# A change to a kernel

A Trainium2 kernel in raw Bass. Each change is traced through the code before it is run; then its result is given, and at the end why.

## The inputs

From the reference program:

~~~python
D_MODEL = 1024
BATCH = 1
SEQ = 512
DEPTH = 1
N_HEADS = 8
HEAD_DIM = 64
ATT_WIDTH = N_HEADS * HEAD_DIM
PATTERNS = ((128, 1), (512, 4), (2048, 16))
SSM_GROUPS = 16
SSM_GROUP_CH = 16
SSM_WIDTH = SSM_GROUPS * SSM_GROUP_CH
SSM_STATE = 64
D_FF = 2048
CONV_W = 3
IN_WIDTH = 3 * ATT_WIDTH + SSM_WIDTH + 2 * D_MODEL
EPS = 1e-6
NEG_INF = -1e30
DEPTH_2 = 2
MIX_WIDTH = D_MODEL
ATTN_HEADS = 8
ATTN_HEAD_DIM = 64
ATTN_DIM = ATTN_HEADS * ATTN_HEAD_DIM
CONV_DIM = D_MODEL // 4
CONV_WIDTH = 3
POOL_WINDOWS = (2, 4, 8, 16)
N_POOL_GROUPS = len(POOL_WINDOWS)
POOL_DIM = D_MODEL // 4
POOL_GD = POOL_DIM // N_POOL_GROUPS
D_FF_2 = 2816
Q_BLOCK = 128
RMS_EPS = 1e-6
SPLIT_SIZES = (ATTN_DIM, ATTN_DIM, ATTN_DIM, CONV_DIM, CONV_DIM, CONV_DIM, POOL_DIM)
IN_PROJ_WIDTH = sum(SPLIT_SIZES)
SPLIT_POINTS = tuple(int(v) for v in np.cumsum(SPLIT_SIZES)[:-1])
_drawn_inputs = setup_inputs
def setup_inputs(seed=0):
    out = dict(first_inputs(seed))
    for name, value in second_inputs(seed + 1).items():
        if name != "x":
            out[name + "_2"] = value
    return out
def setup_inputs(seed=0):
    import zlib
    import numpy as np
    out = dict(_drawn_inputs(seed))
    spreads = {}
    factors = {'g_mix': 8.0,
     'b_gate': 8.0,
     'a_re': 64.0,
     'a_im': 60.408,
     'log_dt': 64.0,
     'b_re': 64.0,
     'b_im': 64.0,
     'c_re': 64.0,
     'c_im': 64.0,
     'b_glu': 8.0,
     'g_ffn': 6.137,
     'b_conv': 8.0}
    for name, (base, spread) in spreads.items():
        noise = np.random.default_rng([zlib.crc32(name.encode()), seed]).standard_normal(out[name].shape)
        drawn = base * np.exp(spread * noise) if base else spread * noise
        out[name] = __import__('jax').numpy.asarray(drawn.astype(out[name].dtype))
    for name, factor in factors.items():
        out[name] = (out[name] * factor).astype(out[name].dtype)
    return out
~~~

## The kernel

This version passes the check below. Parts that the changes do not touch are left out, as marked.

~~~python
from contextlib import ExitStack
import concourse.bass as bass
from concourse import mybir
F32 = mybir.dt.float32
F32R = mybir.dt.float32r
BF16 = mybir.dt.bfloat16
ALU = mybir.AluOpType
ACT = mybir.ActivationFunctionType
P = 128
T = 512
D = 1024
DC = D // P
# ... lines 13 to 15 left out
TB = T // P
# ... lines 17 to 20 left out
STRIDE = 4
CHUNKS = T // STRIDE
HALF1 = 8
HALF2 = 11
RING = HALF2 * P
IN1, MERGE1, OUT1 = 0, 15, 19
FFN1 = 22
FFN1_HALF = HALF1 + DC // 2
LAYER0 = FFN1 + 2 * FFN1_HALF
FIRST_OF_NORM = 1
# ... lines 31 to 35 left out
COLS = {}
# ... lines 37 to 45 left out
TABS = {}
# ... lines 47 to 53 left out
CONV_STEPS = 2
# ... lines 55 to 60 left out
class Steps:
    def __init__(self, eng, sem):
        self.eng, self.sem, self.at, self.calls = eng, sem, 0, 0
    def __call__(self, ins):
        ins.then_inc(self.sem, 1)
        self.at = self.at + 1
        self.calls += 1
        self.eng.wait_ge(self.sem, self.at)
    def enter(self, i, per_turn):
        start = self.at
        self.at = i * per_turn + start
        return start
def program(nc, d):
    ctx = ExitStack()
    with ctx:
        def sb(name, shape, dt=F32):
            return ctx.enter_context(nc.sbuf_tensor(name, shape, dt))
        def sem(name):
            return ctx.enter_context(nc.semaphore(name))
# ... lines 80 to 84 left out
        u_lo = sb("u_lo", [P, DC, T], F32R)
# ... lines 86 to 94 left out
        mod = sb("mod", [P, 48])
        amp = sb("amp", [P, 16])
        c_act = sb("c_act", [P, 8])
# ... lines 98 to 107 left out
        def slot(n, k=1):
            return arena[:, n * T:(n + k) * T]
# ... lines 110 to 112 left out
        sq, x_acc, std, ux = slots(0, 2), slot(2), slot(3), slots(4, 2)
# ... lines 114 to 133 left out
        def in_h(name, at, shape):
            return nc.alloc_sbuf_tensor_at(name, [P] + shape, F32, offset=h_at + at * T * 4)
        C_grown = in_h("C_grown", 0, [2, SSM_TILES, STRIDE + 1, 32])
        K_small = in_h("K_small", 5, [SSM_TILES, P])
        ada_in_h = in_h("ada_in_h", 5, [3, 2 * D])
# ... lines 139 to 142 left out
        ada_late = in_h("ada_late", 17, [2 * D])
        ada_in_u = nc.alloc_sbuf_tensor_at("ada_in_u", [P, 4, 2 * D], F32, offset=u_at)
# ... lines 145 to 147 left out
        within = f_all[:, 6 * T:8 * T].rearrange("p (i n) -> p i n", i=SSM_TILES)
        B_turn = slot(12, 4).rearrange("p (r i n) -> p r i n", r=2, i=SSM_TILES)
        B_grown = slot(8, 4).rearrange("p (r i m c) -> p r i m c", r=2, i=SSM_TILES, m=STRIDE)
# ... lines 151 to 158 stand in the diff
        unit_bank, stat_bank, score, mix, out_bank = banks[0:2], banks[2], banks[3:5], banks[5:7], banks[7]
        z_bank = banks[3:7]
        consts_loaded = sem("consts_loaded")
        x_loaded = sem("x_loaded")
        cols_loaded, masks_loaded = sem("cols_loaded"), sem("masks_loaded")
        ada_loaded = [sem(f"ada_loaded{i}") for i in range(DC)]
# ... lines 165 to 174 left out
        lo_ready = sem("lo_ready")
        unit_done = sem("unit_done")
        taken = [sem(f"taken{i}") for i in range(2)]
# ... lines 178 to 183 stand in the diff
        sq_ready = sem("sq_ready")
        sq_used = sem("sq_used")
        fsq_ready = sem("fsq_ready")
# ... lines 187 to 212 left out
        sig_ready, ym_done, merged_ready, mhi_ready, m_ready = (
            sem(n) for n in ("sig_ready", "ym_done", "merged_ready", "mhi_ready", "m_ready"))
# ... lines 215 to 222 left out
        vec_step, act_step = sem("vec_step"), sem("act_step")
# ... lines 224 to 226 left out
        def col(name, i=0, n=1):
            return cols[:, bass.ds(COLS[name][0] + i, n)]
        def tab(name, a=0, b=None):
            at, n = TABS[name]
            return tabs[:, at + a:at + (n if b is None else b)]
# ... lines 232 to 237 left out
        def ffn2(l, s, half=0):
# ... lines 239 to 247 left out
        def _(sp_eng):
            e = sp_eng
            e.dma_start(cols[:], d["cols"]).then_inc(cols_loaded, 16)
            def load(p, s, src, n):
                if not isinstance(p, int) or p > 0:
                    e.wait_ge(lo_ready, 2 * p + s - 1)
                e.dma_start(raw[:, s, 0:n], src).then_inc(raw_loaded[s], 16)
            def load_pairs(p0, w, first, pairs):
                n = w.shape[2]
                with e.Fori(0, pairs) as i:
                    for s in range(2):
                        load(p0 + i, s, w[bass.ds(first + 2 * i + s, 1), :, :].rearrange("a p n -> p (a n)"), n)
            for k in range(DC):
                e.dma_start(ada_first[k], d["w_ada"][k]).then_inc(ada_loaded[k], 16)
# ... lines 262 to 265 left out
                if k == 5:
                    for s in range(2):
                        load(0, s, d["w_in"][s], D)
# ... lines 269 to 273 left out
            load_pairs(1, d["w_in"], 2, 1)
            for s in range(2):
                e.wait_ge(taken[s], 2)
            for m in range(STRIDE):
# ... lines 278 to 280 left out
                if m == 1:
                    load_pairs(2, d["w_in"], 4, 1)
            load_pairs(3, d["w_in"], 6, 2)
            e.wait_ge(k_taken, 2)
            for m in range(STRIDE):
                at = 32 * (STRIDE - 1 - m)
                e.dma_start(within[32 * m:32 * m + 32, :, at:P], K_small[0:32, :, 0:P - at]).then_inc(within_loaded, 16)
            load_pairs(5, d["w_in"], 10, MERGE1 - 5)
            e.wait_ge(y_taken, 2)
            for n in range(STRIDE):
# ... lines 291 to 311 stand in the diff
                        e.wait_ge(first_done, 2 * (q - 1) + s + 1)
                    else:
                        e.wait_ge(merged_ready, DC)
                    e.dma_start(first_raw[:, s, :], w[first + s]).then_inc(first_loaded[s], 16)
            def turn_heads(l, j):
# ... lines 317 to 320 left out
                        e.wait_ge(taken[h], mix2(l) + 2 * j + 2)
                for src, out in ((q_st, q_turned), (k_st, k_turned)):
                    for h in range(2):
# ... lines 324 to 331 stand in the diff
            for l in range(LAYERS):
                for s in range(2):
                    for half in range(2):
                        n, p0 = 2 * (2 * l + s) + half, ffn2(l, s, half)
                        skip = 1 - half
                        load_pairs(p0 + skip, d["w_gate_up"], 2 * HALF2 * n + 2 * skip, HALF2 - skip)
                        load_pairs(p0 + HALF2, d["w_down2"], DC * n, DC // 2)
# ... lines 339 to 342 left out
                    if s == 0:
                        for n in range(1, MIX2_IN):
                            for h in range(2):
                                load(mix2(l) + n, h, d["w_in2"][2 * MIX2_IN * l + 2 * n + h], D)
                                if h == 0 and n in (2, 4, 6, 8):
                                    turn_heads(l, n // 2 - 1)
                        load_pairs(mix2(l) + MIX2_IN, d["w_out2"], DC * l, 2)
                        e.wait_ge(cat_ready, 4 * l + 4)
                        load_first(FIRST_OF_NORM + 3 * l + 2, d["w_gate_up"], 4 * HALF2 * (2 * l + 1))
                        load_pairs(mix2(l) + MIX2_IN + 2, d["w_out2"], DC * l + 4, DC // 2 - 2)
# ... lines 353 to 361 left out
        def _(e):
# ... lines 363 to 373 left out
            for l in range(LAYERS):
                for s in range(2):
                    for half in range(2):
                        p0, skip = ffn2(l, s, half), 1 - half
# ... lines 378 to 385 left out
        def _(e):
            def unit(p, s, hi, lo, ks, bank=None, first=0, before=None, signal=True, free=1):
                bank = unit_bank[s] if bank is None else bank
# ... lines 389 to 441 left out
            def norm(r):
# ... lines 443 to 448 left out
                token_sums(out_bank, 1, f_sq, 2).then_inc(sums_ready, 1)
# ... lines 450 to 485 left out
            def mixer2(l):
# ... lines 487 to 498 left out
                def head_pair(j):
                    J = HEAD_PAIRS * l + j
# ... lines 501 to 552 left out
                for m in range(2):
                    e.wait_ge(pool_in, 2 * l + m + 1)
                    e.matmul(score[m][:], pool_w[:, m, :], pooled[:, m, :], start=True, stop=True).then_inc(pool_done, 1)
# ... lines 556 to 559 left out
                        e.wait_ge(cat_ready, 4 * l + c - HEAD_PAIRS + 1)
                with e.Fori(0, DC // 2) as i:
                    unit(pm + MIX2_IN + i, 0, from_h, from_h_lo, EIGHT,
# ... lines 563 to 582 stand in the diff
                        e.wait_ge(x_added, c + 1)
# ... lines 584 to 590 stand in the diff
                for m in range(4):
                    t = 4 * n + m
                    mm = e.transpose(bank[:, m * P:(m + 1) * P],
                                     B_grown[:, t // SSM_TILES, t % SSM_TILES, :, :].rearrange("p m c -> p (m c)"),
                                     tab("ident"))
# ... lines 596 to 598 left out
            def inputs():
                e.wait_ge(B_ready, 4)
                e.wait_ge(us_chunked, 16 * 4 * STRIDE)
                for n, bank in enumerate((*score, *mix)):
                    for m in range(4):
                        i = 4 * (n % 2) + m
                        mm = e.matmul(bank[:, m * P:(m + 1) * P], B_turn[:, n // 2, i, :], us_chunk[:, i, :],
                                      start=True, stop=True)
                    mm.then_inc(bu_done, 1)
            def within_stride(n):
# ... lines 609 to 611 left out
                for m in range(4):
                    for part in range(2):
                        mm = e.matmul(stat_bank[0:32, m * P:(m + 1) * P], B_grown[:, part, 4 * n + m, 0, :],
# ... lines 615 to 617 left out
            def outputs(n):
# ... lines 619 to 622 left out
                for m in range(4):
                    i, at = 4 * n + m, m * P
# ... lines 625 to 658 left out
            for j in range(HEAD_PAIRS):
# ... lines 660 to 670 left out
                for n, (p, s) in enumerate(((1, 1), (2, 0), (2, 1), (3, 0))):
# ... lines 672 to 686 left out
            for m in range(2):
                for k in range(2):
                    mm = e.matmul(score[m][:], tab("w_glu", 256 * k + P * m, 256 * k + P * m + P),
                                  gelu_y[:, k, :], start=k == 0, stop=k == 1)
                mm.then_inc(glu_done, 1)
# ... lines 692 to 716 stand in the diff
            e.wait_ge(sq_ready, DC)
            token_sums(out_bank, 1, sq[:, 1, :], 2).then_inc(x1_sums, 1)
            keep_warm(4)
            e.wait_ge(x1_inverse, 1)
            for b in range(TB):
                mm = e.matmul(stat_bank[:, b * P:(b + 1) * P], inv_f[:, b:b + 1].broadcast_to([P, P]), tab("ident"),
# ... lines 723 to 727 left out
            for c in EIGHT:
                e.wait_ge(u1_full, c + 1)
                for s in range(2):
                    mm = e.matmul(score[s][:], first_raw[:, s, c * P:(c + 1) * P], u1[:, c, :], start=c == 0,
# ... lines 732 to 734 left out
            for half in range(2):
                p0 = FFN1 + half * FFN1_HALF
                if half == 0:
                    unit(p0 + 1, 0, from_u, from_u_lo, EIGHT, before=lambda c: e.wait_ge(u_ready, DC + c + 1))
                    in_unit(p0 + 1, 1)
# ... lines 740 to 745 stand in the diff
                for s_ffn in range(2):
                    k_norm = 2 * s_ffn
                    for half in range(2):
# ... lines 749 to 752 left out
                        with e.Fori(2 - 2 * half, HALF2) as i:
# ... lines 754 to 760 left out
        def _(e):
# ... lines 762 to 764 left out
            def refill(p, s, n=D):
# ... lines 766 to 768 left out
                e.activation(w_hi[:, s, 0:n], raw[:, s, 0:n], ACT.Copy).then_inc(hi_ready, 1)
            def square(q, c):
                if c >= 2:
                    e.wait_ge(sq_used, 1 + DC * q + c - 1)
                e.activation(sq[:, c % 2, :], x[:, c, :], ACT.Square).then_inc(sq_ready, 1)
            def token_root(out, src):
                e.activation(out, src, ACT.Sqrt, bias=eps[:], scale=1.0 / D).then_inc(root_ready, 1)
# ... lines 776 to 782 left out
            def norm(r, p, part, g):
# ... lines 784 to 798 left out
                for c in range(DC):
                    e.wait_ge(x_ready, DC * r + c + 1)
                    e.activation(u_all[:, c, :], x[:, c, :], ACT.Identity,
                                 scale=col("norm_g", 2 * r * DC + c)).then_inc(u_full, 1)
                    e.wait_ge(u_full, DC * r + c + 1)
                    e.activation(u_hi[:, c, :], u_all[:, c, :], ACT.Copy).then_inc(uhi_ready, 1)
# ... lines 805 to 810 left out
                e.activation(rstd[:], mix[1][:], ACT.Copy).then_inc(rstd_ready, 1)
            def post_gain(r):
                table, at = (cols, COLS["norm_g"][0]) if r % 3 == 2 else (half_g, 0)
                return lambda c: table[:, bass.ds(at + (2 * r - 1) * DC + c, 1)]
            def root():
                e.activation(std, stat_bank[:], ACT.Sqrt, bias=eps[:], scale=1.0 / D).then_inc(std_ready, 1)
            def shifted(n, shift):
                e.wait_ge(mod_ready, n + 1)
                for c in range(DC):
                    e.wait_ge(ux_ready, DC * n + c + 1)
                    e.activation(u_hi[:, c, :], ux[:, c % 2, :], ACT.Identity,
                                 bias=mod[:, shift + c:shift + c + 1]).then_inc(uhi_ready, 1)
            e.wait_ge(cols_loaded, 16)
            e.activation(c_act[:], col("c", 0, 8), ACT.Silu).then_inc(cact_ready, 1)
            e.activation(co[:, 0, :], col("log_dt", 0, 8), ACT.Exp).then_inc(ssm_act, 1)
            e.wait_ge(ssm_vec, 1)
            e.activation(co[:, 3, :], co[:, 1, :], ACT.Exp)
            e.activation(co[:, 7, :], co[:, 5, :], ACT.Sin)
            e.activation(co[:, 8, :], co[:, 6, :], ACT.Sin).then_inc(ssm_act, 1)
            e.wait_ge(x_loaded, 16)
# ... lines 831 to 844 stand in the diff
                e.activation(slot(12 + n), bank[:], ACT.Copy).then_inc(B_ready, 1)
            for s in range(2):
                refill(IN1 + 1, s)
                e.activation(us[:, s, :].rearrange("p (s k) -> p s k", s=STRIDE),
                             unit_bank[s].rearrange("p (k s) -> p s k", s=STRIDE), ACT.Copy).then_inc(taken[s], 1)
            def stage_q():
                e.activation(q_st, unit_bank[0][:], ACT.Copy, scale=-ATT_SCALE).then_inc(taken[0], 1)
            refill(in_pair(0, 1), 0)
            stage_q()
            def gate(s, g):
                settled()
                e.activation(gates[:, bass.ds(g, 1), :].rearrange("p a t -> p (a t)"), unit_bank[s][:],
                             ACT.Identity, bias=col("b_gate", g)).then_inc(taken[s], 1)
            def take_out(j):
                e.wait_ge(pv_done, j + 1)
                e.activation(h_hi[:, 7 + j, :], out_bank[:], ACT.Copy).then_inc(ohi_ready, 1)
            def heads(j):
# ... lines 862 to 875 left out
                e.activation(k_st, unit_bank[1][:], ACT.Copy).then_inc(taken[1], 1)
                if j:
                    take_out(j - 1)
                else:
                    for n, bank in enumerate((*score, *mix)):
                        e.wait_ge(bu_done, n + 1)
                        e.activation(f[:, n, :], bank[:], ACT.Copy).then_inc(bu_ready, 1)
                refill(in_pair(j, 2), 0)
                e.activation(vT_st, unit_bank[0][:], ACT.Copy).then_inc(taken[0], 1)
                for n, (p, s) in enumerate(((2, 1), (3, 0), (3, 1), (4, 0))):
# ... lines 886 to 894 left out
                    if j == 0 and n < 2:
                        e.wait_ge(k_done, n + 1)
                        e.activation(K_small[0:32, 4 * n:4 * n + 4, :].rearrange("p i n -> p (i n)"),
                                     stat_bank[0:32, :], ACT.Copy).then_inc(k_taken, 1)
                    if last and n in (1, 2):
                        e.wait_ge(y_done, n)
                        e.activation(y_chunk[:, 4 * n - 4:4 * n, :].rearrange("p i k -> p (i k)"), stat_bank[:],
                                     ACT.Copy).then_inc(y_taken, 1)
# ... lines 903 to 910 left out
            refill(MERGE1, 0, 6 * P)
            gate(0, 3 * HEAD_PAIRS + 2)
            for m in range(2):
                e.wait_ge(glu_done, m + 1)
                e.activation(glu_s[:, m, :], score[m][:], ACT.Sigmoid, bias=col("b_glu", m)).then_inc(glu_ready, 1)
            for m in range(2):
                e.wait_ge(yy_ready, m + 1)
                e.activation(h_hi[:, 5 + m, :].rearrange("p (k s) -> p k s", s=STRIDE),
                             ssm_y[:, m, :].rearrange("p (s k) -> p k s", s=STRIDE), ACT.Copy).then_inc(yhi_ready, 1)
            refill(MERGE1, 1, 6 * P)
            gate(1, 3 * HEAD_PAIRS + 3)
            by_branch = gates.rearrange("p (g c) t -> p g c t", g=2)
            def merge(i, n):
                for s in range(2):
                    g = by_branch[:, :, bass.ds(2 * i + s, 1), :].rearrange("p g a t -> p g (a t)")
                    settled()
                    e.activation(g, g, ACT.Sigmoid).then_inc(sig_ready, 1)
                for s in range(2):
                    refill(MERGE1 + i + 1, s, n)
# ... lines 930 to 940 stand in the diff
                        refill(p0 + c // 2 + 1, c % 2)
# ... lines 942 to 948 stand in the diff
            squares_along(0, OUT1, DC - 1)
            e.wait_ge(x1_summed, 1)
            e.activation(root_f, f_sum, ACT.Sqrt, bias=eps[:], scale=1.0 / D).then_inc(x1_root, 1)
            e.wait_ge(mod_ready, 2)
            for c in range(DC):
                e.wait_ge(ux_ready, DC + c + 1)
                e.activation(u1[:, c, :], ux[:, c % 2, :], ACT.Identity,
                             bias=mod[:, 24 + c:25 + c]).then_inc(u1_full, 1)
                e.wait_ge(u1_full, c + 1)
                e.activation(u_hi[:, c, :], u1[:, c, :], ACT.Copy).then_inc(uhi_ready, 1)
                if c == 1:
                    refill(FFN1 + 1, 1)
            e.preload_act_table_set("silu_and_others")
            for half in range(2):
                p0 = FFN1 + half * FFN1_HALF
                def hidden1(i, first=False):
                    banks = score if first else unit_bank
                    if not first:
                        refill(p0 + i + 1, 0)
                    if first:
                        e.wait_ge(first_done, 1)
                    else:
                        e.wait_ge(unit_done, 2 * (p0 + i) + 1)
                    e.wait_ge(prep_ready, 2)
                    e.activation(a_pad[:, 2:T + 2], banks[0][:], ACT.Copy).then_inc(first_taken if first else taken[0], 1)
                    e.wait_ge(conv_ready, HALF1 * half + i + 1)
                    e.activation(ffn_s, ffn_u, ACT.Silu).then_inc(silu_ready, 1)
                    if first:
                        e.wait_ge(first_taken, 2)
                    else:
                        refill(p0 + i + 1, 1)
                        e.wait_ge(taken[1], p0 + i + 2)
                        settled()
                    e.activation(h_hi[:, bass.ds(i, 1), :].rearrange("p a t -> p (a t)"), ffn_h,
                                 ACT.Copy).then_inc(hhi_ready, 1)
# ... lines 984 to 993 left out
            for l in range(LAYERS):
                for s_ffn in range(2):
                    e.preload_act_table_set("silu_and_others")
                    r = 3 * l + 2 * s_ffn + 1
                    for half in range(2):
                        p0 = ffn2(l, s_ffn, half)
                        h0 = 16 + 44 * l + 22 * s_ffn + HALF2 * half
                        def hidden(i, n, ahead=True):
# ... lines 1002 to 1011 left out
                            e.activation(h_hi[:, bass.ds(i, 1), :].rearrange("p a t -> p (a t)"), ffn_h,
                                         ACT.Copy).then_inc(hhi_ready, 1)
# ... lines 1014 to 1032 left out
                    for j in range(HEAD_PAIRS):
                        J = HEAD_PAIRS * l + j
                        def sizes(h):
                            at = 16 * J + 2 * TB * h
# ... lines 1037 to 1041 left out
                        def logs(h):
                            at = 16 * J + 2 * TB * h
                            for n in range(TB):
                                az = softp[:, TB - 1 - n, 0:(n + 1) * P]
                                e.wait_ge(act_step, at + n + 1)
                                e.activation(az, az, ACT.Exp, scale=-1.0).then_inc(act_step, 1)
                            for n in range(TB):
                                az = softp[:, TB - 1 - n, 0:(n + 1) * P]
                                e.wait_ge(act_step, at + TB + n + 1)
# ... lines 1051 to 1072 left out
                        e.activation(h_hi[:, j, :], out_bank[:], ACT.Copy).then_inc(ohi2_ready, 1)
                    for m in range(2):
                        e.wait_ge(conv2_ready, 2 * l + m + 1)
                        e.activation(h_hi[:, 4 + m, :], cx[:, 2 + m, :], ACT.Copy).then_inc(chi_ready, 1)
                    for m in range(2):
                        e.wait_ge(pool_done, 2 * l + m + 1)
                        settled()
                        e.activation(h_hi[:, 6 + m, :], score[m][:], ACT.Identity,
                                     scale=col("pool_scale", 2 * l + m)).then_inc(phi_ready, 1)
# ... lines 1082 to 1085 left out
        def _(e):
# ... lines 1087 to 1092 left out
            def flat(ap):
                return ap.rearrange("p a t -> p (a t)")
# ... lines 1095 to 1170 left out
            def grow(out, n, re, im, conj):
# ... lines 1172 to 1175 left out
                p1, p2 = (arena[:, at * T:at * T + 128 * n].rearrange("p (i m c) -> p i m c", i=SSM_TILES, m=n)
                          for at in (21, 23))
# ... lines 1178 to 1188 left out
            grow(B_grown, STRIDE, b_bar[:, 0, :, :], b_bar[:, 1, :, :], False)
            e.sem_inc(B_padded, 1)
            e.wait_ge(masks_loaded, 16)
# ... lines 1192 to 1206 stand in the diff
                for c in range(DC):
                    if c >= 2:
                        e.wait_ge(u_ready, DC * n + c - 1)
# ... lines 1210 to 1214 left out
            def shift_lo(n, c, shift):
                e.wait_ge(uhi_ready, DC * n + c + 1)
                e.scalar_tensor_tensor(u_lo[:, c, :], ux[:, c % 2, :], mod[:, shift + c:shift + c + 1],
# ... lines 1218 to 1273 left out
            def split_out(j):
                e.wait_ge(ohi_ready, j + 1)
                e.tensor_tensor(h_lo[:, j, :], out_bank[:], as32(h_hi[:, 7 + j, :]), ALU.subtract).then_inc(o_taken, 1)
            def heads(j):
# ... lines 1278 to 1291 left out
                def take_probs(n):
# ... lines 1293 to 1296 left out
                    e.tensor_copy(pT(h, b).rearrange("p i t -> p (i t)"), mix[h][:, 0:(b + 1) * P]).then_inc(
# ... lines 1298 to 1306 left out
                e.tensor_copy(v_nat.rearrange("p i d -> p (i d)"), out_bank[:]).then_inc(v_ready, 1)
# ... lines 1308 to 1323 left out
            for m in range(2):
                e.scalar_tensor_tensor(ssm_y[:, m, :], us[:, m, :], col("d_skip", m), y_raw[:, m, :], ALU.mult,
# ... lines 1326 to 1337 left out
            for i in range(DC // 2):
                for s in range(2):
                    p, c = MERGE1 + i, 2 * i + s
                    g_att = flat(gates[:, bass.ds(c, 1), :])
# ... lines 1342 to 1372 stand in the diff
            e.tensor_reduce(f_sum, out_bank[:, 0:2 * TB].rearrange("p (b n) -> p b n", n=2),
                            mybir.AxisListType.X, ALU.add).then_inc(x1_summed, 1)
            e.wait_ge(x1_root, 1)
            e.reciprocal(inv_f, root_f).then_inc(x1_inverse, 1)
            e.wait_ge(x1_spread, 1)
            for c in range(DC):
                if c >= 2:
                    e.wait_ge(u1_full, c - 1)
                e.scalar_tensor_tensor(ux[:, c % 2, :], x[:, c, :], amp[:, 8 + c:9 + c], stat_bank[:], ALU.mult,
                                       ALU.mult).then_inc(ux_ready, 1)
            for c in range(DC):
                e.wait_ge(uhi_ready, DC + c + 1)
                e.tensor_tensor(u_lo[:, c, :], u1[:, c, :], as32(u_hi[:, c, :]), ALU.subtract).then_inc(u_ready, 1)
            step(e.memset(a_pad[:, 0:2], 0.0))
            e.sem_inc(prep_ready, 1)
            for half in range(2):
                p0 = FFN1 + half * FFN1_HALF
                def hidden1(i, first=False):
                    c = HALF1 * half + i
                    if first:
                        e.wait_ge(first_taken, 1)
                    else:
                        e.wait_ge(taken[0], p0 + i + 2)
                        settled()
                    step(e.tensor_scalar(ffn_u, a_pad[:, 2:T + 2], col("w_conv", c), col("b_conv", c),
                                         ALU.mult, ALU.add))
                    step(e.scalar_tensor_tensor(ffn_u, a_pad[:, 1:T + 1], col("w_conv", 16 + c), ffn_u,
                                                ALU.mult, ALU.add))
                    e.scalar_tensor_tensor(ffn_u, a_pad[:, 0:T], col("w_conv", 32 + c), ffn_u,
                                           ALU.mult, ALU.add).then_inc(conv_ready, 1)
                    e.wait_ge(silu_ready, c + 1)
                    if first:
                        e.wait_ge(first_done, 2)
                        e.tensor_tensor(ffn_h, score[1][:], ffn_s, ALU.mult).then_inc(first_taken, 1)
                    else:
                        e.wait_ge(unit_done, 2 * (p0 + i) + 2)
                        e.tensor_tensor(ffn_h, unit_bank[1][:], ffn_s, ALU.mult).then_inc(taken[1], 1)
                    e.wait_ge(hhi_ready, c + 1)
                    e.tensor_tensor(flat(h_lo[:, bass.ds(i, 1), :]), ffn_h, as32(flat(h_hi[:, bass.ds(i, 1), :])),
# ... lines 1412 to 1424 stand in the diff
                if ahead:
                    e.memset(gf_acc, 0.0)
                if crossed:
                    e.memset(cross_acc, 0.0)
                start, calls = step.at, step.calls
                def row(ap, c):
                    return flat(ap[:, bass.ds(c, 1), :])
# ... lines 1432 to 1434 left out
                def add_cross(p, s, c):
                    e.wait_ge(taken[s], p + 2)
                    settled()
                    step(e.scalar_tensor_tensor(cross, row(x, c), g(c), row(f, c), ALU.mult, ALU.mult))
# ... lines 1439 to 1500 left out
            def take_new(p, s, c):
                settled()
                e.tensor_copy(flat(f[:, bass.ds(c, 1), :]), unit_bank[s][:]).then_inc(taken[s], 1)
# ... lines 1504 to 1506 left out
            def post_gain(r):
                table, at = (cols, COLS["norm_g"][0]) if r % 3 == 2 else (half_g, 0)
# ... lines 1509 to 1520 left out
            for l in range(LAYERS):
# ... lines 1522 to 1526 left out
                for s_ffn in range(2):
                    r = 3 * l + 2 * s_ffn + 1
                    for half in range(2):
                        p0 = ffn2(l, s_ffn, half)
                        h0 = 16 + 44 * l + 22 * s_ffn + HALF2 * half
                        def hidden(i, first=False):
                            p, banks = p0 + i, score if first else unit_bank
                            done, at = (first_done, 2 * (FIRST_OF_NORM + r - 1)) if first else (unit_done, 2 * p)
                            e.wait_ge(done, at + 1)
                            g = e.tensor_tensor(ffn_g, banks[0][:], rstd[:], ALU.mult)
                            g.then_inc(first_taken if first else taken[0], 1)
                            e.wait_ge(done, at + 2)
# ... lines 1539 to 1547 left out
                            e.tensor_tensor(flat(h_lo[:, bass.ds(i, 1), :]), ffn_h,
                                            as32(flat(h_hi[:, bass.ds(i, 1), :])), ALU.subtract).then_inc(h_ready, 1)
# ... lines 1550 to 1596 left out
                    def split_out(j):
                        e.wait_ge(ohi2_ready, HEAD_PAIRS * l + j + 1)
                        e.tensor_tensor(h_lo[:, j, :], out_bank[:], as32(h_hi[:, j, :]), ALU.subtract).then_inc(o2_taken, 1)
                    def head_pair(j):
                        J = HEAD_PAIRS * l + j
# ... lines 1602 to 1640 left out
                        e.tensor_copy(v_nat.rearrange("p i d -> p (i d)"), out_bank[:]).then_inc(v2_ready, 1)
# ... lines 1642 to 1661 left out
                    e.tensor_tensor(k_st, score[1][:], rstd[:], ALU.mult).then_inc(first_taken, 1)
# ... lines 1663 to 1683 left out
def _layout(a):
# ... lines 1685 to 1691 left out
    row, colm = np.arange(P)[:, None], np.arange(P)[None, :]
# ... lines 1693 to 1730 left out
    out["w_merge"] = np.concatenate([_tiles(lead["w_proj_ssm"]), _tiles(lead["w_proj_att"])], axis=2)
    out["w_out"] = _tiles(lead["w_out"])
    up = _tiles(lead["w_up"]).reshape(2, 16, P, D)
# ... lines 1734 to 1763 left out
~~~

## The check

Each version is built for the chip and then run in the instruction-level simulator with its race detector on. The run must end, and the outputs must be finite and agree with the reference within bounds. A version can fail by a data race, a semaphore race, a deadlock, NaN or inf, wrong values, a read of memory that it has not written, or a refusal by the build. The simulator fills memory that was never written with NaN and refuses most reads of bytes that still belong to an earlier tile.

## Change 1, to the kernel above

~~~diff
--- before.py
+++ after.py
@@ -151,8 +151,10 @@
         b_bar = slot(25)[:, 0:2 * SSM_TILES * SSM_CH].rearrange("p (r i c) -> p r i c", r=2, i=SSM_TILES)
         ada_in_f = f.rearrange("p (n c) t -> p n (c t)", c=4)
         ada_first = [ada_in_u[:, n, :] for n in range(4)] + [ada_in_h[:, n, :] for n in range(3)] + [slot(12, 4)]
-        ada_rest = [ada_in_f[:, 0, :], ada_in_f[:, 1, :], ada_late[:]]
-        ada_row = [slot(20), slot(21), slot(20)]
+        ada_gate = f.rearrange("p (n c) t -> p n (c t)", c=2)
+        ada_shift = [ada_late[:], ada_in_f[:, 0, :], ada_in_f[:, 1, :]]
+        ada_row = slot(20)
+        gate_sum, shift_sum, gate2_sum = slot(20, 2), slot(18, 4), slot(24, 2)
         x_sq = slots(0, 8)
         banks = [ctx.enter_context(nc.psum_tensor(n, [P, T], F32)) for n in
                  ("unit_bank0", "unit_bank1", "stat_bank", "score0", "score1", "mix0", "mix1", "out_bank")]
@@ -178,6 +180,7 @@
         cact_ready = sem("cact_ready")
         ada_used = sem("ada_used")
         row_ready, mod_turned = sem("row_ready"), sem("mod_turned")
+        ada_added = sem("ada_added")
         x_squared, x_added = sem("x_squared"), sem("x_added")
         mod_ready = sem("mod_ready")
         prep_ready = sem("prep_ready")
@@ -291,21 +294,29 @@
                 for q in range(4):
                     e.dma_start(by_step(y_raw[32 * q:32 * q + 32], n),
                                 head_of(y_chunk[32 * n:32 * n + 32], q)).then_inc(y_loaded, 16)
-            def load_ada(n):
-                if n >= 3:
-                    e.wait_ge(ada_used, DC + n - 2)
-                else:
+            def load_ada_gate(k, loaded):
+                if k >= 4:
+                    e.wait_ge(ada_added, loaded + 2 * (k - 3))
+                row = k if loaded == 0 else DC + 3 * k + 2
+                e.dma_start(ada_gate[:, k % 4, :], d["w_ada_rows"][row]).then_inc(ada_loaded[k], 16)
+            def load_ada_shift(k):
+                if k == 1 or k == 2:
+                    e.wait_ge(ada_added, 2 * DC)
+                if k >= 3:
+                    e.wait_ge(ada_added, 2 * DC + 4 * (k - 2))
+                for h in range(2):
+                    e.dma_start(ada_shift[k % 3][:, h * D:(h + 1) * D], d["w_ada_rows"][DC + 3 * k + h]).then_inc(
+                        ada_loaded[k], 16)
+            for c in range(DC):
+                load(MERGE1 + c // 2, c % 2, d["w_merge"][c], 6 * P)
+                if c == 0:
                     e.wait_ge(y_ready, 2)
-                k = n % DC
-                for h, a in enumerate((DC + 3 * k + 1, DC + 3 * k + 2) if n >= DC else (k, DC + 3 * k)):
-                    e.dma_start(ada_rest[n % 3][:, h * D:(h + 1) * D], d["w_ada_rows"][a]).then_inc(ada_loaded[k], 16)
-            for u in range(2 * DC):
-                w, p = (d["w_merge"], MERGE1) if u < DC else (d["w_out"], OUT1)
-                load(p + u % DC // 2, u % 2, w[u % DC], w.shape[2])
-                if u == 0:
-                    load_ada(0)
-                if u < 2 * DC - 1:
-                    load_ada(u + 1)
+                    load_ada_gate(0, 0)
+                if c < DC - 1:
+                    load_ada_gate(c + 1, 0)
+            for c in range(DC):
+                load(OUT1 + c // 2, c % 2, d["w_out"][c], D)
+                load_ada_shift(c)
             def load_first(q, w, first):
                 for s in range(2):
                     if q:
@@ -324,8 +335,17 @@
                         e.dma_start(out[HD * h:HD * h + HD, :], src[HD - HD * h:P - HD * h, :]).then_inc(qk_turned, 16)
             load_first(0, d["w_up"], 0)
             for half in range(2):
-                skip = 1 - half
-                load_pairs(FFN1 + half * FFN1_HALF + skip, d["w_up"], 2 * (HALF1 * half + skip), HALF1 - skip)
+                if half == 0:
+                    load_pairs(FFN1 + 1, d["w_up"], 2, 1)
+                    e.wait_ge(ada_added, 6 * DC)
+                    for k in range(4):
+                        load_ada_gate(k, 6 * DC)
+                    load_pairs(FFN1 + 2, d["w_up"], 4, 4)
+                    for k in range(4, DC):
+                        load_ada_gate(k, 6 * DC)
+                    load_pairs(FFN1 + 6, d["w_up"], 12, HALF1 - 6)
+                else:
+                    load_pairs(FFN1 + FFN1_HALF, d["w_up"], 2 * HALF1, HALF1)
                 load_pairs(FFN1 + half * FFN1_HALF + HALF1, d["w_down"], DC * half, DC // 2)
                 if half == 0:
                     load_first(FIRST_OF_NORM, d["w_gate_up"], 0)
@@ -563,20 +583,26 @@
                          before=cat_chunk)
                     unit(pm + MIX2_IN + i, 1, from_h, from_h_lo, EIGHT)
                 norm(3 * l + 2)
-            def ada_part(m, k, src, bank):
-                e.wait_ge(ada_loaded[k], 16 + 32 * m)
+            def ada_part(k, src, bank):
+                e.wait_ge(ada_loaded[k], 16)
                 for q in range(4):
                     mm = e.matmul(bank[32 * q:32 * q + 32, :], c_act[:, k:k + 1].broadcast_to([P, 32]),
                                   src[:, q * T:(q + 1) * T], start=k == 0, stop=k == DC - 1)
                 mm.then_inc(ada_used, 1)
-            def turn_ada(m, bank):
-                e.wait_ge(row_ready, m + 1)
+            def turn_ada(bank):
+                e.wait_ge(row_ready, 1)
                 for b in range(TB):
-                    mm = e.transpose(bank[:, b * P:(b + 1) * P], ada_row[m][:, b * P:(b + 1) * P], tab("ident"))
+                    mm = e.transpose(bank[:, b * P:(b + 1) * P], ada_row[:, b * P:(b + 1) * P], tab("ident"))
+                mm.then_inc(mod_turned, 1)
+            def reduce_ada(bank, added, src, n):
+                e.wait_ge(ada_added, added)
+                for c in range(n):
+                    mm = e.matmul(bank[:, c:c + 1], src[:, c * P:(c + 1) * P], tab("ones", 0, 1), start=True,
+                                  stop=True)
                 mm.then_inc(mod_turned, 1)
             e.wait_ge(cact_ready, 1)
             for k in EIGHT:
-                ada_part(0, k, ada_first[k], out_bank)
+                ada_part(k, ada_first[k], out_bank)
                 if k in (2, 3):
                     e.wait_ge(masks_loaded, 16)
                     for c in (2 * k - 4, 2 * k - 3):
@@ -584,7 +610,7 @@
                         mm = e.matmul(stat_bank[:], tab("ones"), x_sq[:, 2 * c, :], start=c == 0, stop=c == 3)
                     if k == 3:
                         mm.then_inc(sq_used, 1)
-            turn_ada(0, score[0])
+            turn_ada(score[0])
             e.wait_ge(row_ready, 1)
             e.wait_ge(B_padded, 1)
             for n, bank in enumerate((score[1], mix[0], mix[1], out_bank)):
@@ -692,25 +718,18 @@
             in_unit(in_pair(HEAD_PAIRS, 1), 1)
             e.wait_ge(y_split, 2)
             e.wait_ge(o_taken, HEAD_PAIRS + 1)
-            def ada_rest_part(n):
-                ada_part(1 + n // DC, n % DC, ada_rest[n % 3], mix[n // DC])
             for c in EIGHT:
                 p, s = MERGE1 + c // 2, c % 2
                 unit(p, s, lambda k: h_hi[:, 5 + k, :], lambda k: h_lo[:, 4 + k, :], range(2),
                      bank=score[s], signal="first")
                 unit(p, s, lambda k: h_hi[:, 7 + k, :], lambda k: h_lo[:, k, :], range(4), first=2,
                      signal="last")
-                ada_rest_part(c)
             for c in EIGHT:
                 unit(OUT1 + c // 2, c % 2, from_u, from_u_lo, EIGHT,
                      before=(lambda k: e.wait_ge(m_ready, k + 1)) if c == 0 else None)
                 if c == 0:
-                    turn_ada(1, out_bank)
-                if c == 0:
-                    ada_rest_part(DC)
-                if c < DC - 1:
-                    ada_rest_part(DC + 1 + c)
-            turn_ada(2, mix[0])
+                    reduce_ada(out_bank, 2 * DC, gate_sum, DC)
+            reduce_ada(score[0], 6 * DC, shift_sum, 2 * DC)
             e.wait_ge(sq_used, 1 + DC - 1)
             token_sums(out_bank, 0, x_acc, 2)
             keep_warm(3)
@@ -740,6 +759,8 @@
                 with e.Fori(2 - 2 * half, HALF1) as i:
                     in_unit(p0 + i, 0)
                     in_unit(p0 + i, 1)
+                if half == 0:
+                    reduce_ada(out_bank, 8 * DC, gate2_sum, DC)
                 down(p0 + HALF1, HALF1 * half, HALF1)
             norm(0)
             for l in range(LAYERS):
@@ -831,14 +852,14 @@
             e.wait_ge(prep_ready, 1)
             for c in range(DC):
                 e.activation(x_sq[:, c, :], x[:, c, :], ACT.Square).then_inc(x_squared, 1)
-            def take_row(m, bank):
-                e.wait_ge(ada_used, DC * (m + 1))
-                e.activation(ada_row[m], bank[:], ACT.Copy).then_inc(row_ready, 1)
+            def take_row():
+                e.wait_ge(ada_used, DC)
+                e.activation(ada_row, out_bank[:], ACT.Copy).then_inc(row_ready, 1)
             e.wait_ge(sq_used, 1)
             root()
             for s in range(2):
                 refill(0, s)
-            take_row(0, out_bank)
+            take_row()
             shifted(0, 0)
             for n, bank in enumerate((score[1], mix[0], mix[1], out_bank)):
                 e.wait_ge(B_turned, n + 1)
@@ -930,11 +951,10 @@
                     e.wait_ge(merged_ready, 2 * i + s + 1)
                     settled()
                     e.activation(u_hi[:, bass.ds(2 * i + s, 1), :].rearrange("p a t -> p (a t)"),
-                                 slot(22 + s), ACT.Copy).then_inc(mhi_ready, 1)
+                                 out_bank[:], ACT.Copy).then_inc(mhi_ready, 1)
             with e.Fori(0, DC // 2 - 1) as i:
                 merge(i, 6 * P)
             merge(DC // 2 - 1, D)
-            take_row(1, mix[0])
             def squares_along(q, p0, refills):
                 for c in range(DC):
                     if c < refills:
@@ -942,7 +962,6 @@
                     if c:
                         e.wait_ge(taken[(c - 1) % 2], p0 + (c - 1) // 2 + 2)
                         square(q, c - 1)
-                take_row(2, mix[1])
                 e.wait_ge(taken[1], p0 + DC // 2 + 1)
                 square(q, DC - 1)
             e.preload_act_table_set("sqrt_and_others")
@@ -1192,15 +1211,26 @@
             e.tensor_scalar(mask_b[:], tab("strict"), 1e30, -1e30, ALU.mult, ALU.add)
             def by_row(ap):
                 return ap.rearrange("p (q b) -> p q b", b=TB)
-            def take_mod(m, bank):
+            def add_ada(k, loaded, added, src, halves, total):
+                e.wait_ge(ada_loaded[k], loaded)
+                if k:
+                    e.wait_ge(ada_added, added + len(halves) * k)
+                for q, bank in enumerate(halves):
+                    w = src[:, q * T:(q + 1) * T]
+                    out = total[:, q * T:(q + 1) * T] if k == DC - 1 else bank[:]
+                    if k:
+                        e.scalar_tensor_tensor(out, w, c_act[:, k:k + 1], bank[:], ALU.mult, ALU.add).then_inc(ada_added, 1)
+                    else:
+                        e.tensor_scalar(out, w, c_act[:, 0:1], None, ALU.mult).then_inc(ada_added, 1)
+            def take_reduced(m, bank, at, n):
                 e.wait_ge(mod_turned, m + 1)
-                step(e.tensor_tensor(by_row(mod[:, 16 * m:16 * m + 16]),
-                                     bank.rearrange("p (b q r) -> p q b r", b=TB, q=4)[:, :, :, 0],
-                                     by_row(col("b_ada", 16 * m, 16)), ALU.add))
+                step(e.tensor_tensor(mod[:, at:at + n], bank[:, 0:n], col("b_ada", at, n), ALU.add))
             def amplify(n, g_name, scale):
                 step(e.scalar_tensor_tensor(amp[:, 8 * n:8 * n + 8], mod[:, scale:scale + 8], 1.0,
                                             col(g_name, 0, 8), ALU.add, ALU.mult))
-            take_mod(0, score[0])
+            e.wait_ge(mod_turned, 1)
+            step(e.tensor_tensor(by_row(mod[:, 0:16]), score[0].rearrange("p (b q r) -> p q b r", b=TB, q=4)[:, :, :, 0],
+                                 by_row(col("b_ada", 0, 16)), ALU.add))
             amplify(0, "g_mix", 8)
             e.sem_inc(mod_ready, 1)
             def modulate(n, shift):
@@ -1342,31 +1372,34 @@
                     g_ssm = flat(gates[:, bass.ds(c + DC, 1), :])
                     e.wait_ge(sig_ready, c + 1)
                     e.wait_ge(unit_done, 2 * p + s + 1)
-                    step(e.tensor_tensor(slot(24), score[s][:], g_ssm, ALU.mult))
+                    step(e.tensor_tensor(stat_bank[:], score[s][:], g_ssm, ALU.mult))
                     e.tensor_tensor(slot(25), unit_bank[s][:], g_att, ALU.mult).then_inc(taken[s], 1)
                     e.wait_ge(taken[s], p + 2)
-                    e.tensor_tensor(slot(22 + s), slot(24), slot(25), ALU.add).then_inc(merged_ready, 1)
+                    e.tensor_tensor(out_bank[:], stat_bank[:], slot(25), ALU.add).then_inc(merged_ready, 1)
+                    add_ada(c, 32, 0, ada_gate[:, c % 4, :], mix, gate_sum)
                     e.wait_ge(mhi_ready, c + 1)
-                    e.tensor_tensor(flat(u_lo[:, bass.ds(c, 1), :]), slot(22 + s),
+                    e.tensor_tensor(flat(u_lo[:, bass.ds(c, 1), :]), out_bank[:],
                                     as32(flat(u_hi[:, bass.ds(c, 1), :])), ALU.subtract).then_inc(m_ready, 1)
-            take_mod(1, out_bank)
+            take_reduced(1, out_bank, 16, DC)
             def take_update(p, s, c, gate):
                 xc = flat(x[:, bass.ds(c, 1), :])
                 e.wait_ge(unit_done, 2 * p + s + 1)
                 e.scalar_tensor_tensor(xc, unit_bank[s][:], mod[:, bass.ds(gate + c, 1)], xc, ALU.mult,
                                        ALU.add).then_inc(taken[s], 1)
-            step(e.memset(x_acc, 0.0))
+            step(e.memset(stat_bank[:], 0.0))
             for k in range(DC):
+                add_ada(k, 64, 2 * DC, ada_shift[k % 3], (*score, *mix), shift_sum)
                 take_update(OUT1 + k // 2, k % 2, k, 16)
                 if k:
                     e.wait_ge(sq_ready, k)
-                    step(e.tensor_tensor(x_acc, x_acc, sq[:, (k - 1) % 2, :], ALU.add))
+                    step(e.tensor_tensor(x_acc if k == DC - 1 else stat_bank[:], stat_bank[:], sq[:, (k - 1) % 2, :],
+                                         ALU.add))
                     e.sem_inc(sq_used, 1)
             def gated_update(p0, gate):
                 with e.Fori(0, DC // 2) as i:
                     for s in range(2):
                         take_update(p0 + i, s, 2 * i + s, gate)
-            take_mod(2, mix[0])
+            take_reduced(2, score[0], 24, 2 * DC)
             amplify(1, "g_ffn", 32)
             e.sem_inc(mod_ready, 1)
             e.wait_ge(x1_sums, 1)
@@ -1412,13 +1445,18 @@
                                     ALU.subtract).then_inc(h_ready, 1)
                 if half == 0:
                     hidden1(0, True)
-                skip = 1 - half
-                with e.Fori(skip, HALF1) as i:
-                    start = step.enter(i - skip if skip else i, CONV_STEPS)
-                    hidden1(i)
-                step.at = start + (HALF1 - skip) * CONV_STEPS
                 if half == 0:
+                    for i in range(1, HALF1):
+                        add_ada(i - 1, 80, 6 * DC, ada_gate[:, (i - 1) % 4, :], mix, gate2_sum)
+                        hidden1(i)
+                    add_ada(DC - 1, 80, 6 * DC, ada_gate[:, 3, :], mix, gate2_sum)
+                    take_reduced(3, out_bank, 40, DC)
                     gated_update(p0 + HALF1, 40)
+                else:
+                    with e.Fori(0, HALF1) as i:
+                        start = step.enter(i, CONV_STEPS)
+                        hidden1(i)
+                    step.at = start + HALF1 * CONV_STEPS
             def norm(r, p, take, part, g, update):
                 ahead, crossed, late = r < NORMS - 1, 0 < r < NORMS - 1, r % 3 == 2
                 e.memset(f_acc, 0.0)
~~~

### Trace

1. The hunks, in order.
- Buffers: `ada_gate` is `f` in four parts of 2T; `ada_shift` is `ada_late` and the two halves of `f`; `gate_sum` = slots 20-21, `shift_sum` = slots 18-21, `gate2_sum` = slots 24-25.
- New semaphore `ada_added`.
- SP: `load_ada_gate`, `load_ada_shift` replace `load_ada`; waits on `ada_added`, increments on `ada_loaded[k]`.
- SP: FFN1 half 0 loads split, eight more gate loads.
- PE: `ada_part` and `turn_ada` lose `m`; new `reduce_ada` (one-column matmuls, increments `mod_turned`).
- PE: `ada_rest_part` removed; `reduce_ada` into `out_bank`, `score[0]`, later `out_bank`.
- ACT: `take_row` once only; `u_hi` copied from `out_bank`.
- DVE: `add_ada`, `take_reduced`; merge goes through `stat_bank` and `out_bank`; squares accumulate in `stat_bank`; FFN1 half 0 unrolled.

2. Do the `ada_loaded[k]` counts agree? First load 16, gate load 32, two shift DMAs 64, second gate load 80. `add_ada` waits 32, 64, 80: each the full count. Gate load k waits for nothing from the first load directly, but `y_ready` lies far behind PE's wait at 16. The shift DMAs k=0 have no new wait: they could lift `ada_loaded[0]` past 32 early? They follow `load(OUT1, 0)`, which waits `lo_ready` ≥ 37; DVE passed its wait at 32 in merge c=0 if the lo split sits in its stream there. Those lines are left out.

3. `ada_added` counts. Gate: 2 per k, total 16. Shift: 4 per k, 16 to 48 = `6 * DC`. Second gate: 48 to 64 = `8 * DC`. Gate load k=4 waits 2 (k=0 read), k=7 waits 8 (k=3 read). Shift k=1,2 wait 16, freeing `f`; k=3 waits 20 (k=0 done), k=7 waits 36 (k=4 done, same buffer 1). DVE's own wait `added + len(halves) * k` orders each accumulation: k=1 of the gate waits 2. All increments come from DVE. The counts hold.

4. Does the modulation land in the right columns? Old m=1 loaded rows k and DC+3k into `mod` 16..31, m=2 rows DC+3k+1, DC+3k+2 into 32..47. New: row k → 16..23, DC+3k+h → 24..39, DC+3k+2 → 40..47. `reduce_ada` computes `src[:, cP:(c+1)P].T @ ones`, giving column c on partitions. Each matmul has `start=True` on its own column; the Trainium skill, "PSUM — Partial Sum Buffer", states that `first_mm` clears bits and leaves data, so earlier columns survive. Mapping correct.

5. Operand legality. `tensor_tensor(stat_bank, score[s], g_ssm)`, `(out_bank, stat_bank, slot(25))`, `scalar_tensor_tensor(out, w, c_act, bank)`, `(x_acc or stat_bank, stat_bank, sq)`: one PSUM tensor input each, fp32 PSUM writes. Legal under the one-PSUM-input rule.

6. Merge on DVE, `out_bank`, c=0: DVE writes `out_bank`, increments `merged_ready`; ACT waits `merged_ready` 1, reads, increments `mhi_ready`; DVE waits `mhi_ready` 1 and reads `out_bank` with `.then_inc(m_ready, 1)`. At c=1 DVE writes `out_bank` again. ACT's read is closed by the `mhi_ready` wait. DVE's own read at c=0 is followed by `step(...)` into `stat_bank`, whose wait passes only after a later DVE instruction completes; with the strict FIFO queue this covers it. The `stat_bank` write at c=1 against its read at c=0: `merged_ready` → ACT → `mhi_ready` wait closes it.

7. `reduce_ada(out_bank, 2 * DC, gate_sum, DC)`: PE writes `out_bank` columns 0..7. Is DVE's last read of `out_bank` (the `u_lo` subtract, c=7) done? It comes after `ada_added` = 16, so that wait is not enough. But the unit before it, c=0, has `before=lambda k: e.wait_ge(m_ready, k + 1)`, reaching 8, the increment of that very subtract; ACT's read precedes it through `mhi_ready` 8. `take_reduced(1)` waits `mod_turned` 2. Closed by `m_ready`.

8. `gate_sum` against `shift_sum`: slots 20-21 overlap. DVE writes `shift_sum` only at k=7, after passing `mod_turned` 2. Ordered.

9. Shift accumulation writes `score[0]`, `score[1]`, `mix` from DVE at k=0. PE's last writes to `score` are the merge units, waited via `unit_done`; DVE's reads were `step`ped. `mix` was last read by gate k=7 (`ada_added` 15, 16); at shift k=0 no `ada_added` wait is issued, but `take_reduced(1)` and the memset are `step`s in between, and `mod_turned` 2 follows PE's wait at 16. `reduce_ada(score[0], 48)` writes after all DVE reads of `score`. `take_reduced(2)` reads before `mod_ready` 2; PE's `first_raw` matmuls into `score` wait `u1_full`, which follows `mod_ready` 2. No gap here.

10. Squares. `memset(stat_bank)`, k=1..6 accumulate sq 0..5 in `stat_bank`, k=7 writes `x_acc` = sum + sq 6. `sq_used` reaches 8; PE reads `x_acc`. PE writes `stat_bank` next after `x1_inverse`, later than all. The memset follows a `step`, covering the c=7 read.

11. Removed `take_row(2)` on ACT waited on `ada_used`, copied `mix[1]` and raised `row_ready` for the removed `turn_ada(2, mix[0])`. Removed `ada_part` was PE's; DVE now reads `c_act` without a `cact_ready` wait, but PE waited on it and DVE passed `mod_turned` 1. Transitively ordered.

12. Can SP and DVE block each other in FFN1 half 0? SP loads pair FFN1+1, waits 48 (already reached before FFN), gates 0..3, pairs FFN1+2..5, then gate 4 (waits 50) … gate 7 (waits 56, `add_ada(3)` before `hidden1(4)`). `hidden1(3)` needs pair +3 and refill of +4: loaded. Pair +5, s=1 waits `lo_ready` 2p = release of pair +4, s=1, produced around `hidden1(3)`; that needs only gates ≤ 2. `add_ada(4)` before `hidden1(5)` needs gate 4, after pair +5: available. Pair +6 follows gate 7, needing `add_ada(3)`, which follows `hidden1(3)`. The cycle does not close. In the merge, gate c+1 follows load c and waits for `add_ada(c-3)`; in OUT1, shift k waits for k−3 (k=1 waits 16, after merge c=7, whose ACT side refills OUT1 s=0,1 first: `load(OUT1, 1)` precedes `load_ada_shift(1)`). Free of cycles.

13. `step` count: the unrolled loop advances `step.at` by 2 per call, 14 in all, plus one for `take_reduced(3)`; half 1 enters from the current value. Consistent.

14. Third reduction. `reduce_ada(out_bank, 64)` after DVE's reduce of `out_bank` (`x1_summed`), long past. `take_reduced(3)` precedes `gated_update(..., 40)`; PE issues the reduction before `down`, so no block. Second gate k=0 writes `mix`, last read by shift k=7, covered by `mod_turned` 3. `gate2_sum` in slots 24-25, written at k=7 before `down`: whether `ffn_h`, `a_pad` or similar alias those slots, or `f` holds `u1` while the gates load into it, is in lines left out.

15. Forecast. No printed line leaves an access unordered, and counts, columns and operands agree. The riskiest new access is PE's `reduce_ada` write to `out_bank` against DVE's last merge read, closed by `e.wait_ge(m_ready, k + 1)` at k=7. Aliasing of slots 18-25 and `f` stays undecided by the printed lines. The version is expected to pass.

Verdict before the run: it passes the check (chance of passing: 62 in 100).

### Result

The version passed the check. It also gave the right result on a Trainium2 chip.

## Why change 1 passed

A near version failed with a data race:

~~~text
PsumBankConflict: PSUM bank conflict (core 0): DVE READ(out_bank) and the earlier PE WRITE(out_bank) both use PSUM bank 7, partitions 0-31, and nothing orders them: the earlier instruction is PE instruction #1414 and engine DVE is only synchronized with PE instructions through #1404.
Prior Instruction I-3295 :  PE Matmult out=[dt.float32@out_bank_set+5:[[512, 128], [1, 1]]] in=[dt.float32@tabs_set+256:[[2304, 128], [1, 1]], dt.float32@arena_set+768:[[13312, 128], [1, 128]]] start_tensor_calc=True stop_tensor_calc=True tile_size=(128, 128) tile_position=(0, 0) 
[cut]
~~~

From that version to this one (the hunks that bear on the fault; 3 others are left out):

~~~diff
--- before.py
+++ after.py
@@ -595,8 +595,8 @@
                     mm = e.transpose(bank[:, b * P:(b + 1) * P], ada_row[:, b * P:(b + 1) * P], tab("ident"))
                 mm.then_inc(mod_turned, 1)
-            def reduce_ada(added, src, n):
+            def reduce_ada(bank, added, src, n):
                 e.wait_ge(ada_added, added)
                 for c in range(n):
-                    mm = e.matmul(out_bank[:, 16 + c:17 + c], src[:, c * P:(c + 1) * P], tab("ones", 0, 1), start=True,
+                    mm = e.matmul(bank[:, c:c + 1], src[:, c * P:(c + 1) * P], tab("ones", 0, 1), start=True,
                                   stop=True)
                 mm.then_inc(mod_turned, 1)
@@ -729,6 +729,6 @@
                      before=(lambda k: e.wait_ge(m_ready, k + 1)) if c == 0 else None)
                 if c == 0:
-                    reduce_ada(2 * DC, gate_sum, DC)
-            reduce_ada(6 * DC, shift_sum, 2 * DC)
+                    reduce_ada(out_bank, 2 * DC, gate_sum, DC)
+            reduce_ada(score[0], 6 * DC, shift_sum, 2 * DC)
             e.wait_ge(sq_used, 1 + DC - 1)
             token_sums(out_bank, 0, x_acc, 2)
@@ -1223,7 +1223,7 @@
                     else:
                         e.tensor_scalar(out, w, c_act[:, 0:1], None, ALU.mult).then_inc(ada_added, 1)
-            def take_reduced(m, at, n):
+            def take_reduced(m, bank, at, n):
                 e.wait_ge(mod_turned, m + 1)
-                step(e.tensor_tensor(mod[:, at:at + n], out_bank[:, 16:16 + n], col("b_ada", at, n), ALU.add))
+                step(e.tensor_tensor(mod[:, at:at + n], bank[:, 0:n], col("b_ada", at, n), ALU.add))
             def amplify(n, g_name, scale):
                 step(e.scalar_tensor_tensor(amp[:, 8 * n:8 * n + 8], mod[:, scale:scale + 8], 1.0,
@@ -1400,5 +1400,5 @@
                     for s in range(2):
                         take_update(p0 + i, s, 2 * i + s, gate)
-            take_reduced(2, 24, 2 * DC)
+            take_reduced(2, score[0], 24, 2 * DC)
             amplify(1, "g_ffn", 32)
             e.sem_inc(mod_ready, 1)
~~~

The second reduction was the weak place. Straight after `reduce_ada(score[0], 6 * DC, shift_sum, 2 * DC)`, PE runs `token_sums(out_bank, 0, x_acc, 2)` and `token_sums(out_bank, 1, sq[:, 1, :], 2)`. These wait on `sq_used` and `sq_ready`. DVE raises `sq_used` to 8 before `take_reduced(2, ...)`, so neither wait covers that read.

The near version put the reduction in `out_bank[:, 16 + c:17 + c]`. Its message names a PE write to `out_bank_set+5` from `arena_set+768`. That is `sq[:, 1, :]` (512) plus block 2 (256), column 2·2+1, so the second `token_sums`. The DVE read's own line is cut from the message, but DVE was synchronized through PE #1404, ten instructions earlier. The only printed DVE read of `out_bank` between the wait for `mod_turned` 3 and the wait for `x1_sums` is `take_reduced(2, 24, 2 * DC)` on columns 16..31, which waits only for `mod_turned` 3. The columns are disjoint, but the Trainium skill, "PSUM — Partial Sum Buffer", states that two engines on one bank × quadrant collide whatever the addresses. The message agrees. The near version was not run on a chip.

Passing `score[0]` as the bank keeps it right. PE's next printed write to `score` waits `u1_full`, behind `mod_ready` 2, which DVE raises after the stepped read. The first reduction can stay in `out_bank`, because `take_reduced(1, ...)` is stepped before `sq_used` reaches 8. Before the change, `turn_ada(2, mix[0])` kept this read off `out_bank`.

The trace in hindsight. No step's conclusion is found false. Step 11 misnames what went: `ada_part` stays for `ada_first`, and `ada_rest_part` is what was removed. Step 9 decided it: the read of `score[0]` precedes `mod_ready` 2, and the next matmuls into `score` wait `u1_full`. The trace never set the following `token_sums` writes to `out_bank` against the reductions. Step 7 checked the write against the earlier merge reads and noted the `mod_turned` wait of `take_reduced(1)`, but not PE's next write to that bank, and step 15 ranked `m_ready` riskiest, whereas the near run broke at the second reduction's bank.

Steps 2 and 14 rested on left-out lines, as did step 10 for the target of `keep_warm`. Step 6 leaned on queue order. The clean simulator run and the right chip result settle the early `ada_loaded[0]` doubt and the aliasing of `f` and the slots for these runs.

To carry over. When a small PE result is parked in a PSUM bank for DVE to read, check PE's next writes to that bank × quadrant, at any columns, for a wait raised after that read completes, unless DVE's read itself waits for those writes. Disjoint columns in one bank × quadrant do not separate two engines.
